# A change to a kernel

A Trainium2 kernel in Tile. Each change is traced through the code before it is run; then its result is given, and at the end why.

## The inputs

From the reference program:

~~~python
D_MODEL = 1024
BATCH = 1
SEQ = 512
DEPTH = 1
MEM_LEN = 256
HEAD_DIM = 64
ATTN_WIDTH = D_MODEL // 2
N_Q_HEADS = ATTN_WIDTH // HEAD_DIM
N_KV_HEADS = N_Q_HEADS // 4
Q_PER_KV = N_Q_HEADS // N_KV_HEADS
WINDOW = 128
BLOCK = 128
CONV_CH = D_MODEL // 4
CONV_WIDTH = 31
MEM_WIDTH = D_MODEL // 4
N_MEM_HEADS = MEM_WIDTH // HEAD_DIM
MIX_WIDTH = ATTN_WIDTH + CONV_CH + MEM_WIDTH
ROPE_THETA = 500000.0
ROPE_DIM = HEAD_DIM // 4
D_FF = 256 * math.ceil(8 * D_MODEL / 3 / 256)
EPS = 1e-6
Q_COLS = N_Q_HEADS * HEAD_DIM
KV_COLS = N_KV_HEADS * HEAD_DIM
GLU_COLS = 2 * CONV_CH
MQ_COLS = N_MEM_HEADS * HEAD_DIM
IN_COLS = Q_COLS + 2 * KV_COLS + GLU_COLS + MQ_COLS
SPLITS = [Q_COLS, Q_COLS + KV_COLS, Q_COLS + 2 * KV_COLS, Q_COLS + 2 * KV_COLS + GLU_COLS]
kernel_name = "hymba_conformer_swa_sink_memory_layer"
_drawn_inputs = setup_inputs
def setup_inputs(seed: int = 0) -> dict:
    key = jax.random.key(seed)
    ks = jax.random.split(key, 32)
    f32 = jnp.float32
    def w(k, shape, fan_in):
        return jax.random.normal(k, shape, f32) * (fan_in ** -0.5)
    def gain(k, shape):
        return 1.0 + 0.05 * jax.random.normal(k, shape, f32)
    L = DEPTH
    start = jax.random.randint(ks[2], (BATCH, 1), 0, 1024, dtype=jnp.int32)
    positions = start + jnp.arange(SEQ, dtype=jnp.int32)[None, :]
    return {
        "x": jax.random.normal(ks[0], (BATCH, SEQ, D_MODEL), f32),
        "mem": jax.random.normal(ks[1], (BATCH, MEM_LEN, D_MODEL), f32),
        "positions": positions,
        "g_ffn1": gain(ks[3], (L, D_MODEL)),
        "w_ffn1_gate": w(ks[4], (L, D_MODEL, D_FF), D_MODEL),
        "w_ffn1_up": w(ks[5], (L, D_MODEL, D_FF), D_MODEL),
        "w_ffn1_down": w(ks[6], (L, D_FF, D_MODEL), D_FF),
        "g_mix": gain(ks[7], (L, D_MODEL)),
        "w_in": w(ks[8], (L, D_MODEL, IN_COLS), D_MODEL),
        "g_q": gain(ks[9], (L, HEAD_DIM)),
        "g_k": gain(ks[10], (L, HEAD_DIM)),
        "sinks": 0.5 * jax.random.normal(ks[11], (L, N_Q_HEADS), f32),
        "w_dw": w(ks[12], (L, CONV_WIDTH, CONV_CH), CONV_WIDTH),
        "b_dw": 0.02 * jax.random.normal(ks[13], (L, CONV_CH), f32),
        "g_conv_ln": gain(ks[14], (L, CONV_CH)),
        "b_conv_ln": 0.02 * jax.random.normal(ks[15], (L, CONV_CH), f32),
        "g_mem": gain(ks[16], (L, D_MODEL)),
        "w_mem_kv": w(ks[17], (L, D_MODEL, 2 * MQ_COLS), D_MODEL),
        "g_mq": gain(ks[18], (L, HEAD_DIM)),
        "g_mk": gain(ks[19], (L, HEAD_DIM)),
        "w_out": w(ks[20], (L, MIX_WIDTH, D_MODEL), MIX_WIDTH),
        "g_ffn2": gain(ks[21], (L, D_MODEL)),
        "w_ffn2_gate": w(ks[22], (L, D_MODEL, D_FF), D_MODEL),
        "w_ffn2_up": w(ks[23], (L, D_MODEL, D_FF), D_MODEL),
        "w_ffn2_down": w(ks[24], (L, D_FF, D_MODEL), D_FF),
    }
def setup_inputs(seed=0):
    import zlib
    import numpy as np
    out = dict(_drawn_inputs(seed))
    spreads = {}
    factors = {'g_ffn1': 2.764,
     'g_mix': 3.065,
     'g_q': 8.0,
     'g_k': 8.0,
     'sinks': 200.0,
     'b_dw': 19.486,
     'g_conv_ln': 15.702,
     'b_conv_ln': 41.492,
     'g_mem': 8.0,
     'g_mq': 8.0,
     'g_mk': 8.0,
     'g_ffn2': 2.888}
    for name, (base, spread) in spreads.items():
        noise = np.random.default_rng([zlib.crc32(name.encode()), seed]).standard_normal(out[name].shape)
        drawn = base * np.exp(spread * noise) if base else spread * noise
        out[name] = __import__('jax').numpy.asarray(drawn.astype(out[name].dtype))
    for name, factor in factors.items():
        out[name] = (out[name] * factor).astype(out[name].dtype)
    return out
~~~

## The kernel

This version passes the check below. Parts that the changes do not touch are left out, as marked.

~~~python
import math
from contextlib import ExitStack
import numpy as np
import concourse.bass as bass
import concourse.tile as tile
from concourse import mybir
F32 = mybir.dt.float32
F32R = mybir.dt.float32r
BF16 = mybir.dt.bfloat16
I32 = mybir.dt.int32
AF = mybir.ActivationFunctionType
ALU = mybir.AluOpType
AX = mybir.AxisListType
P = 128
T = 512
KT = 8
NF = 22
NB = 4
ML = 256
HD = 64
# ... lines 21 to 23 left out
C_G1, C_GM, C_G2, C_GMEM = 0, 8, 16, 24
# ... lines 25 to 29 left out
C_N = C_INVF + 1
STARTS = [[0], [1], [2, 3], [4, 5], [6, 7]]
# ... lines 32 to 34 left out
scoresM10 turnM00 turnM01 softM10 c softM11 weightsM1 facK c valuesM0 normK turnV c ropeK c turnM10 turnM11
pS0 ropeS0 pS1 sumA valuesM1 facA ropeS1 c c pS2 c scoresS01 c scoresS00 softS00 softS01 c weightsS0 ropeS2
pS3 scoresS10 softS10 c scoresS11 sumB facB turnS00 turnS01 softS11 scoresS20 c weightsS1 c out0_01 c c c
valuesS0 turnS10 scoresS21 out1_01 softS20 out1_2 ropeS3 softS21 c c turnS11 weightsS2 valuesS1 scoresS30
turnS20 out0_2 scoresS31 softS31 turnS21 softS30 out2_0123 out1_3 weightsS3 c out0_3 valuesS2 out3_0123 c
ln_mean ln_square turnS30 ln_var out4_0123 c turnS31 out5_0123 valuesS3 ln_swish
# ... lines 41 to 83 stand in the diff
        self.nc.vector.tensor_tensor(lo[:, c], raw[:, c], hi[:, c].bitcast(F32), op=ALU.subtract)
    def next(self):
# ... lines 86 to 93 stand in the diff
    keep = ctx.enter_context(tc.tile_pool(name="keep", bufs=1))
    wpool = ctx.enter_context(tc.tile_pool(name="wpool", bufs=1))
    tmp = ctx.enter_context(tc.tile_pool(name="tmp", bufs=1))
    psum = ctx.enter_context(tc.tile_pool(name="psum", bufs=1, space=bass.MemoryType.PSUM))
    uid = [0]
    def nm(s):
        uid[0] += 1
        return f"{s}_{uid[0]}"
    def mm_bank():
        return psum.tile([P, T], F32, tag="mm", name=nm("mm"), bufs=4)
    def sc_bank():
        return psum.tile([P, T], F32, tag="sc", name=nm("sc"), bufs=2)
    def tp_bank():
        return psum.tile([P, T], F32, tag="tp", name=nm("tp"), bufs=2)
    def work():
# ... lines 109 to 150 stand in the diff
    wact = small(4)
    DVE.memset(wact, 0.0)
    ACT.activation(wact, wact, AF.Silu)
    wps = tp_bank()
    for i in range(N_WARM):
        PE.matmul(wps, warm[:, :P], warm, start=True, stop=True)
    W.split_to(2)
    for ks in STARTS:
        nc.sync.dma_start(x[:, ks[0] : ks[-1] + 1], a["xT"][:, ks[0] : ks[-1] + 1])
        for i in range(2):
# ... lines 161 to 167 stand in the diff
    DVE.memset(pair, 0.0)
    DVE.memset(pair[0:64, 0:1], 1.0)
    DVE.memset(pair[64:128, 1:2], 1.0)
    avg = keep.tile([P, P], F32, name="avg")
    DVE.memset(avg, 1.0 / 256.0)
    rb = keep.tile([P, T], F32, name="rb")
    rtok = keep.tile([P, NB], F32, name="rtok")
    rtok2 = keep.tile([P, NB], F32, name="rtok2")
    def rsqrt(out, v, shape):
        n = int(np.prod(shape[1:]))
        h = small(n)[:, :n]
        yy = small(n)[:, :n]
        if len(shape) == 3:
            h = h.rearrange("p (a b) -> p a b", b=shape[2])
            yy = yy.rearrange("p (a b) -> p a b", b=shape[2])
        DVE.tensor_scalar(out.bitcast(I32), v.bitcast(I32), -0.5, float(0x5F3759DF), op0=ALU.mult, op1=ALU.add)
        DVE.tensor_scalar(h, v, -0.5, None, op0=ALU.mult)
        for _ in range(3):
            DVE.tensor_tensor(yy, out, out, op=ALU.mult)
            DVE.tensor_tensor(yy, yy, h, op=ALU.mult)
            DVE.scalar_tensor_tensor(out, yy, 1.5, out, op0=ALU.add, op1=ALU.mult)
    def mm3(ps, wh, wl, ks, hi, lo, first, last, woff=0):
        for i, k in enumerate(ks):
            w = slice((k - woff) * P, (k - woff + 1) * P)
# ... lines 192 to 203 stand in the diff
        def add(self, d, on_pool=False):
            sq = work() if d else tmp.tile([P, T], F32, tag="sqsum", name=nm("sqsum"), bufs=1)
            if on_pool:
                POOL.tensor_tensor(sq, x[:, d], x[:, d], op=ALU.mult)
            else:
                ACT.activation(sq, x[:, d], AF.Square)
            if d == 0:
                self.sum = sq
            elif d < KT - 1:
                POOL.tensor_tensor(self.sum, self.sum, sq, op=ALU.add)
            else:
                DVE.tensor_tensor(self.sum, self.sum, sq, op=ALU.add)
        def stats(self):
            self.ps = tp_bank()
            for b in range(NB):
                PE.matmul(self.ps[:, b : b + 1], self.sum[:, b * P : (b + 1) * P], ones, start=True, stop=True)
            v = small(NB)
            DVE.tensor_scalar(v, self.ps[:, :NB], 1.0 / 1024.0, EPS, op0=ALU.mult, op1=ALU.add)
            rsqrt(rtok, v, (P, NB))
            self.bc = work()
            DVE.tensor_copy(
                self.bc.rearrange("p (b m) -> p b m", b=NB), rtok.unsqueeze(2).to_broadcast([P, NB, P])
            )
        def spread(self):
            ps = tp_bank()
            for b in range(NB):
# ... lines 230 to 297 stand in the diff
        scaled_split(ks[0], C_G1)
        for i in range(2):
            W.split_piece(i, slice(ks[0] * P, (ks[-1] + 1) * P))
        for k in ks[1:]:
            scaled_split(k, C_G1)
    W.split_to(3)
    for k in range(KT):
        norm.add(k, on_pool=k < 4)
    mk = keep.tile([P, 2, ML], F32, name="mk")
    mv = keep.tile([P, 2, ML], F32, name="mv")
    cosb = keep.tile([P, T], F32, name="cosb")
    sinb = keep.tile([P, T], F32, name="sinb")
# ... lines 310 to 331 stand in the diff
                    g = par[:, C_GMEM + k : C_GMEM + k + 1]
                    r = raw[:, r0 + j * ML : r0 + (j + 1) * ML]
                    s = slice(j * ML, (j + 1) * ML)
                    ACT.activation(hi[:, s], r, AF.Identity, scale=g)
                    DVE.scalar_tensor_tensor(lo[:, s], r, g, hi[:, s].bitcast(F32), op0=ALU.mult, op1=ALU.subtract)
# ... lines 337 to 343 stand in the diff
        def sums():
            tot = st["tot"]
            ssum = tp_bank()
            for b in range(2):
                for j in range(2):
                    PE.matmul(ssum[:, b : b + 1], tot[:, j * ML + b * P : j * ML + (b + 1) * P], ones, start=j == 0, stop=j == 1)
            v = small(2)
            DVE.tensor_scalar(v, ssum[:, :2], 1.0 / 1024.0, EPS, op0=ALU.mult, op1=ALU.add)
            rm = keep.tile([P, 2], F32, name="rm")
            rsqrt(rm, v, (P, 2))
            st.update(rm=rm)
        def part1():
            mh, ml, rm = st["mh"], st["ml"], st["rm"]
            hk = lambda k: mh[k // 2][:, (k % 2) * ML : (k % 2 + 1) * ML]
            lk = lambda k: ml[k // 2][:, (k % 2) * ML : (k % 2 + 1) * ML]
            kps = mm_bank()
            stat = tp_bank()
            for t in range(2):
                wh, wl = W.next()
                mm3(kps[:, t * ML : (t + 1) * ML], wh, wl, range(8), hk, lk, True, True)
            sq = work()
            ACT.activation(sq, kps, AF.Square)
            ACT.activation(mk.rearrange("p t m -> p (t m)"), kps, AF.Identity, scale=par[:, C_GMK : C_GMK + 1])
            vps = mm_bank()
            for c in range(2):
                wh, wl = W.next()
                st[f"v{c}"] = (wh, wl)
            for b in range(2):
                o = vps[:, b * ML : (b + 1) * ML]
                for c in range(2):
                    wh, wl = st[f"v{c}"]
# ... lines 375 to 383 left out
            for t in range(2):
                for b in range(2):
                    c = (t * 2 + b) * 2
                    PE.matmul(stat[:, c : c + 2], sq[:, t * ML + b * P : t * ML + (b + 1) * P], pair, start=True, stop=True)
# ... lines 388 to 390 left out
            v3 = v.rearrange("p (t bh) -> p t bh", t=2)
# ... lines 392 to 395 left out
            DVE.tensor_scalar(v, v, EPS, None, op0=ALU.add)
# ... lines 397 to 401 left out
            bc = work()
            DVE.tensor_copy(bc.rearrange("p (c m) -> p c m", c=8), f.unsqueeze(2).to_broadcast([P, 8, HD]))
            st["bc"] = bc
        def part2():
            ps = tp_bank()
            for i in range(4):
                s = slice(i * P, (i + 1) * P)
# ... lines 409 to 419 stand in the diff
        A1, A2 = 6.25, 17.0 / 512.0
        rest = TWO_PI - A1 - A2
        q = 2.0 ** -22
        A3 = round(rest / q) * q
        A4 = rest - A3
        B1 = 6.28125
        rest = TWO_PI - B1
# ... lines 427 to 432 stand in the diff
        DVE.tensor_scalar(k1, ang, 1.0 / (TWO_PI * 4096.0), MAGIC, op0=ALU.mult, op1=ALU.add)
        DVE.tensor_scalar(k1, k1, MAGIC, 4096.0, op0=ALU.subtract, op1=ALU.mult)
        for c in (A1, A2, A3):
            DVE.scalar_tensor_tensor(ang, k1, -c, ang, op0=ALU.mult, op1=ALU.add)
        DVE.scalar_tensor_tensor(u, k1, -A4, ang, op0=ALU.mult, op1=ALU.add)
        DVE.tensor_scalar(k2, u, 1.0 / TWO_PI, MAGIC, op0=ALU.mult, op1=ALU.add)
        DVE.tensor_scalar(k2, k2, MAGIC, None, op0=ALU.subtract)
        for c in (B1, B2, B3):
            DVE.scalar_tensor_tensor(ang, k2, -c, ang, op0=ALU.mult, op1=ALU.add)
        DVE.scalar_tensor_tensor(ang, k1, -A4, ang, op0=ALU.mult, op1=ALU.add)
        DVE.tensor_scalar(ang, ang, 3.1415925, -3.1415925, op0=ALU.min, op1=ALU.max)
        ACT.activation(sinb, ang, AF.Sin)
        ACT.activation(k1, ang, AF.Abs)
# ... lines 446 to 468 stand in the diff
    par, ident, x, rb, rtok, rtok2 = (e[n] for n in ("par", "ident", "x", "rb", "rtok", "rtok2"))
    ones, pair, avg, mk, mv, cosb, sinb = (e[n] for n in ("ones", "pair", "avg", "mk", "mv", "cosb", "sinb"))
# ... lines 471 to 478 stand in the diff
    vtok = mix.tile([P, NB, P], F32, name="vtok")
    for i in range(2):
        POOL.memset(pad[:, i, 0:30], 0.0)
    def qtile():
        return mix.tile([P, T], F32, tag="q", name=nm("q"), bufs=4)
    def ptile():
        return mix.tile([P, 2, ML], F32, tag="p", name=nm("p"), bufs=8)
    def pttile():
        return mix.tile([P, T], F32, tag="pt", name=nm("pt"), bufs=8)
    def proj():
        wh, wl = W.next()
        ps = mm_bank()
        mm3(ps, wh, wl, range(8), xhk, xlk, True, True)
        return ps
    def glu(i, ps_a, ps_g):
        t = work()
        DVE.tensor_tensor(t, ps_g, rb, op=ALU.mult)
        ACT.activation(t, t, AF.Sigmoid)
        t2 = work()
        DVE.tensor_tensor(t2, ps_a, rb, op=ALU.mult)
        DVE.tensor_tensor(pad[:, i, 30 : 30 + T], t2, t, op=ALU.mult)
    def taps():
        w = lambda i, j: par[:, C_WDW + i * TAPS + j : C_WDW + i * TAPS + j + 1]
# ... lines 502 to 512 left out
        for _ in range(n):
# ... lines 514 to 517 left out
        ACT.activation(raw, ps, AF.Identity, scale=par[:, gcol : gcol + 1])
        return sq
    def head_sums(sqs):
        st = tp_bank()
# ... lines 522 to 547 left out
        POOL.tensor_tensor(s, s, sinb, op=ALU.mult)
        DVE.tensor_tensor(u, q, cosb, op=ALU.mult)
        DVE.tensor_tensor(q, u, s, op=ALU.add)
    class Attend:
        def __init__(self, q, fac, nfac, kt, vt, windowed, t):
            self.q, self.fac, self.nfac, self.kt, self.vt, self.win, self.t = q, fac, nfac, kt, vt, windowed, t
            self.p, self.pt, self.banks = {}, {}, {}
            self.den = mix.tile([P, NB * 2], F32, tag="den", name=nm("den"), bufs=3)
            self.neg = mix.tile([P, NB * 2], F32, tag="neg", name=nm("neg"), bufs=3)
        def cols(self, n):
            return slice(P, 2 * P) if self.win and n == 0 else slice(0, 2 * P)
        def scores(self, j):
# ... lines 560 to 563 left out
            for i in range(2):
                n = 2 * j + i
                c = self.cols(n)
                for h in range(2):
                    rows = slice(h * HD, (h + 1) * HD)
                    ks = slice((n - 1) * P + c.start, (n - 1) * P + c.stop) if self.win else slice(0, ML)
# ... lines 570 to 573 left out
        def soft(self, j):
# ... lines 575 to 585 left out
            for h in range(2):
                ps = self.banks[j][h].rearrange("p (n k) -> p n k", n=2)
# ... lines 588 to 615 left out
        def turn(self, h):
            if self.win:
                slots = [(0, 0), (1, 0), (1, 1), (2, 1), (2, 2), (3, 2), (3, 3)]
                groups = [slots[:4], slots[4:]]
            else:
                groups = [[(n, b) for n in range(NB)] for b in range(2)]
            for g in groups:
                ps = tp_bank()
# ... lines 624 to 628 left out
                ACT.copy(s[:, :w], ps[:, :w])
                for i, (n, b) in enumerate(g):
                    self.pt[h, n, b] = (s, i)
        def values(self, yt):
            ps = tp_bank()
            if self.win:
                for n in range(NB):
                    for b in ([n - 1, n] if n else [0]):
                        for h in range(2):
                            s, i = self.pt[h, n, b]
                            PE.matmul(
                                ps[h * HD : (h + 1) * HD, n * P : (n + 1) * P], self.vt[:, b, h * HD : (h + 1) * HD],
                                s[:, i * P : (i + 1) * P], start=b == max(n - 1, 0), stop=b == n, skip_group_check=True,
                            )
            else:
                for b in range(2):
                    for h in range(2):
                        hh = (2 * self.t + h) * HD
                        s, _ = self.pt[h, 0, b]
                        PE.matmul(
                            ps[h * HD : (h + 1) * HD, :], self.vt[:, b, hh : hh + HD], s,
                            start=b == 0, stop=b == 1, skip_group_check=True,
# ... lines 651 to 658 stand in the diff
    mm3(ps_g, *h_g, range(7), xhk, xlk, True, False)
    mm3(ps_a, *h_a, [7], xhk, xlk, False, True)
    mm3(ps_g, *h_g, [7], xhk, xlk, False, True)
    norm.stats()
    DVE.tensor_tensor(rtok2, rtok, rtok, op=ALU.mult)
    ps_a1 = proj()
    norm.spread()
# ... lines 666 to 669 left out
    def project(name):
        ps = proj()
        if name == "V":
            v["vraw"] = work()
            ACT.copy(v["vraw"], ps)
        elif name == "K":
            v["sqK"] = head_stats(ps, kT, C_GK)
        else:
            v[name] = qtile()
            v["sq" + name] = head_stats(ps, v[name], C_GMQ if name[0] == "M" else C_GQ)
    def sums(name, *tiles):
        v["st" + name] = head_sums([v["sq" + t] for t in tiles])
    def factors(name, *tiles):
# ... lines 683 to 687 left out
        for i, t in enumerate(tiles):
            c = slice(8 * i, 8 * i + 8)
# ... lines 690 to 694 left out
    def key_factor():
        kfac = mix.tile([P, 8], F32, name="kfac")
        head_factor(v["stK"], 1, kfac, 1.0)
        v["kbc"] = work()
        DVE.tensor_copy(v["kbc"].rearrange("p (c m) -> p c m", c=8), kfac.unsqueeze(2).to_broadcast([P, 8, HD]))
    def transposed(src):
        ps = tp_bank()
        for b in range(NB):
            s = slice(b * P, (b + 1) * P)
            PE.transpose(ps[:, s], src[:, s], ident)
        return ps
    def key_norm():
        DVE.tensor_tensor(kT, kT, transposed(v["kbc"]), op=ALU.mult)
    def value_turn():
        DVE.tensor_tensor(
# ... lines 710 to 717 stand in the diff
        if d not in wa:
            wa[d] = W.next()
            banks[d] = mm_bank() if d < 4 else sc_bank()
        mm3(banks[d], *wa[d], ks, yhk, ylk, ks[0] == 0, False)
    def ln_mean():
        pump(TAPS)
        both = work()
        DVE.tensor_tensor(both, conv[:, 0], conv[:, 1], op=ALU.add)
        mean = tp_bank()
        PE.matmul(mean, avg, both, start=True, stop=True)
        for i in range(2):
            DVE.tensor_tensor(conv[:, i], conv[:, i], mean, op=ALU.subtract)
    def ln_square():
        v["csq"] = []
        for i in range(2):
            s = work()
            ACT.activation(s, conv[:, i], AF.Square)
            v["csq"].append(s)
        DVE.tensor_tensor(s, v["csq"][0], s, op=ALU.add)
    def ln_var():
        vs = tp_bank()
        for b in range(NB):
            PE.matmul(vs[:, b : b + 1], v["csq"][1][:, b * P : (b + 1) * P], ones, start=True, stop=True)
# ... lines 741 to 746 left out
    def ln_swish():
        ps = transposed(v["lbc"])
# ... lines 749 to 774 left out
        for ks in ("01", "2", "3", "0123"):
# ... lines 776 to 786 left out
    for d in range(6):
        mm3(banks[d], *wc[d // 4], [6, 7], yhk, ylk, False, True, woff=6 - 2 * (d % 4))
        finish(d)
    for d in range(6, KT):
        banks[d] = mm_bank()
        mm3(banks[d], *W.next(), range(6), yhk, ylk, True, False)
        mm3(banks[d], *wc[1], [6, 7], yhk, ylk, False, True, woff=6 - 2 * (d % 4))
        finish(d)
    return nxt
def _gate_up(g, u):
    return np.ascontiguousarray(
        np.stack([w[0].reshape(KT, P, NF, P).transpose(2, 1, 0, 3) for w in (g, u)], axis=1)
    )
def _columns(w):
    k, n = w.shape
    return np.ascontiguousarray(w.reshape(k // P, P, n // P, P).transpose(2, 1, 0, 3))
def _head_pairs(w):
    return w.reshape(w.shape[0], 2, 4, HD).transpose(0, 2, 1, 3).reshape(w.shape[0], 512)
def _layout(i):
    i = {k: np.asarray(v) for k, v in i.items()}
    out = {}
    out["xT"] = np.ascontiguousarray(i["x"][0].T.reshape(KT, P, T).transpose(1, 0, 2))
    out["memT"] = np.ascontiguousarray(i["mem"][0].T.reshape(KT, P, ML).transpose(1, 0, 2))
# ... lines 810 to 817 stand in the diff
    tiles = {"K": k, "V": v}
    tiles.update({f"M{t}": mq[:, t * P : (t + 1) * P] for t in range(2)})
    tiles.update({f"S{t}": q[:, t * P : (t + 1) * P] for t in range(4)})
    cols = [u[:, 0:128], u[:, 256:384], u[:, 128:256], u[:, 384:512]] + [tiles[t] for t in TILES]
    out["win"] = _columns(np.concatenate(cols, axis=1))
    w = i["w_mem_kv"][0]
    out["wmk"] = _columns(w[:, :256])
    out["wmv"] = np.ascontiguousarray(w[:, 256:].reshape(KT, P, 256).transpose(1, 0, 2))
    w = i["w_out"][0]
    r = np.concatenate([w[768:], _head_pairs(w[:512].T).T, w[512:768]], axis=0)
    two = lambda m: np.ascontiguousarray(m.reshape(2, P, KT, P).transpose(1, 2, 0, 3))
    out["wout_a"] = _columns(r[:512, :768])
    out["wout_b"] = two(r[512:768])
    out["wout_c"] = two(r[768:])
    out["wout_z"] = _columns(r[:768, 768:])
    par = np.zeros((P, C_N), np.float32)
    for c, n in ((C_G1, "g_ffn1"), (C_GM, "g_mix"), (C_G2, "g_ffn2"), (C_GMEM, "g_mem")):
        par[:, c : c + KT] = i[n][0].reshape(KT, P).T
    for c, n in ((C_GQ, "g_q"), (C_GK, "g_k"), (C_GMQ, "g_mq"), (C_GMK, "g_mk")):
        par[:, c] = np.tile(i[n][0], 2)
    for c, n in ((C_BDW, "b_dw"), (C_GLN, "g_conv_ln"), (C_BLN, "b_conv_ln")):
        par[:, c : c + 2] = i[n][0].reshape(2, P).T
    wd = i["w_dw"][0]
# ... lines 841 to 866 left out
~~~

## The check

Each version is built for the chip and then run in the instruction-level simulator with its race detector on. The run must end, and the outputs must be finite and agree with the reference within bounds. A version can fail by a data race, a semaphore race, a deadlock, NaN or inf, wrong values, a read of memory that it has not written, or a refusal by the build. The simulator fills memory that was never written with NaN and refuses most reads of bytes that still belong to an earlier tile. Tile gives a tile its slot at its first write; tiles of one tag take their slots in the order in which the code first writes them, while other ready work may be reordered; a deadlock over slots is found when the kernel is built.

## Change 1, to the kernel above

~~~diff
--- before.py
+++ after.py
@@ -41,43 +41,79 @@
 """.split()
 TILES = [s[1:] for s in ORDER if s[0] == "p"]
 ON_DVE = [(0,), (1, 3), (1, 3), (2, 3), (1, 3), (1, 3)]
-DOWN_CUTS = [(0, 8), (8, 16), (16, 22)]
+ROUNDS = [(0, 4), (4, 8), (8, 12), (12, 16), (16, 20), (20, 22)]
+N_DIRECT = 3
+N_ACT = 20
+SUM_BUFS = 3
+MEM_F = 17
+B_Q1, B_Q2, B_T3, B_T4, B_21, B_22, B_11 = range(7)
 class Weights:
-    def __init__(self, nc, pool, chunks, dma_ahead, conv_ahead, bufs):
-        self.nc, self.pool, self.chunks = nc, pool, chunks
+    def __init__(self, nc, pool, dma_ahead, conv_ahead, bufs):
+        self.nc, self.pool = nc, pool
         self.dma_ahead, self.conv_ahead, self.bufs = dma_ahead, conv_ahead, bufs
-        self.raw, self.split, self.piece = {}, {}, {}
+        self.loads, self.items = [], []
+        self.raw, self.after, self.split, self.piece = {}, {}, {}, {}
+        self.sums = {}
+        self.extra = None
         self.by_hand = 2
         self.loaded = self.done = self.at = 0
+    def add(self, ap):
+        self.loads.append(ap)
+        i = len(self.loads) - 1
+        self.items.append((i, ap.shape[1], "w", lambda: self.raw[i]))
+    def add_pair(self, gate, up):
+        self.loads += [gate, up]
+        i = len(self.loads) - 2
+        self.after[i + 1] = lambda: self.make_sums(i)
+        self.items.append((i, 1024, "w", lambda: self.raw[i]))
+        self.items.append((i + 1, 1024, "w", lambda: self.sums[i][0]))
+        self.items.append((i + 1, 1024, "w", lambda: self.sums[i][1]))
+        self.items.append((i + 1, 512, "v", lambda: self.raw[i + 1][:, 512:]))
+    def make_sums(self, i):
+        nc = self.nc
+        g, u = self.raw[i], self.raw[i + 1]
+        s12 = self.extra.tile([P, 1024], F32, tag="sum", name=f"s12_{i}", bufs=SUM_BUFS)
+        s43 = self.extra.tile([P, 1024], F32, tag="sum", name=f"s43_{i}", bufs=SUM_BUFS)
+        l, r = slice(0, 512), slice(512, 1024)
+        nc.vector.tensor_tensor(s12[:, l], u[:, l], u[:, r], op=ALU.add)
+        nc.vector.tensor_tensor(s12[:, r], g[:, l], s12[:, l], op=ALU.add)
+        nc.vector.tensor_tensor(s43[:, l], g[:, r], s12[:, r], op=ALU.add)
+        nc.gpsimd.tensor_tensor(s43[:, r], g[:, l], u[:, l], op=ALU.add)
+        self.sums[i] = (s12, s43)
     def load_to(self, n):
-        while self.loaded < min(n, len(self.chunks)):
+        while self.loaded < min(n, len(self.loads)):
             i = self.loaded
-            ap = self.chunks[i]
-            cols = ap.shape[1]
+            ap = self.loads[i]
             raw = self.pool.tile([P, 1024], F32, tag="wraw", name=f"wraw{i}", bufs=self.bufs[0])
-            self.raw[i] = (raw, cols)
+            self.raw[i] = raw
             if i >= self.by_hand:
-                self.nc.sync.dma_start(raw[:, :cols], ap)
+                self.nc.sync.dma_start(raw[:, : ap.shape[1]], ap)
             self.loaded += 1
     def split_to(self, n):
         nc = self.nc
-        while self.done < min(n, len(self.chunks)):
+        while self.done < min(n, len(self.items)):
             i = self.done
-            self.load_to(i + 1)
-            raw, cols = self.raw.pop(i)
-            hi = self.pool.tile([P, 1024], F32R, tag="whi", name=f"whi{i}", bufs=self.bufs[1])
-            lo = self.pool.tile([P, 1024], F32R, tag="wlo", name=f"wlo{i}", bufs=self.bufs[2])
+            need, cols, tag, src = self.items[i]
+            self.load_to(need + 1)
+            if need in self.after:
+                self.after.pop(need)()
+            pool = self.pool if tag == "w" else self.extra
+            width = 1024 if tag == "w" else 512
+            bufs = self.bufs[1:] if tag == "w" else (1, 1)
+            hi = pool.tile([P, width], F32R, tag=tag + "hi", name=f"{tag}hi{i}", bufs=bufs[0])
+            lo = pool.tile([P, width], F32R, tag=tag + "lo", name=f"{tag}lo{i}", bufs=bufs[1])
             if i < self.by_hand:
-                self.piece[i] = (raw, hi, lo)
+                self.piece[i] = (src(), hi, lo)
             else:
+                raw = src()
                 nc.scalar.copy(hi[:, :cols], raw[:, :cols])
                 nc.vector.tensor_tensor(lo[:, :cols], raw[:, :cols], hi[:, :cols].bitcast(F32), op=ALU.subtract)
-            self.split[i] = (hi, lo, cols)
+            self.split[i] = (hi, lo)
             self.done += 1
             if i >= self.by_hand:
-                self.load_to(i + 1 + self.dma_ahead)
+                self.load_to(need + 1 + self.dma_ahead)
     def load_piece(self, i, c):
-        self.nc.sync.dma_start(self.piece[i][0][:, c], self.chunks[i][:, c])
+        self.nc.sync.dma_start(self.piece[i][0][:, c], self.loads[i][:, c])
     def split_piece(self, i, c):
         raw, hi, lo = self.piece[i]
         self.nc.scalar.copy(hi[:, c], raw[:, c])
@@ -86,8 +122,14 @@
         i = self.at
         self.at += 1
         self.split_to(i + 1 + self.conv_ahead)
-        hi, lo, cols = self.split.pop(i)
-        return hi, lo
+        return self.split.pop(i)
+def per_load(r):
+    return 8 // (ROUNDS[r][1] - ROUNDS[r][0])
+def groups(r, i, n):
+    if r < 0:
+        return range(0)
+    m = KT // per_load(r)
+    return range(i * m // n, (i + 1) * m // n)
 def layer(tc, ctx, a):
     nc = tc.nc
     PE, ACT, DVE, POOL = nc.tensor, nc.scalar, nc.vector, nc.gpsimd
@@ -109,42 +151,44 @@
         return tmp.tile([P, T], F32, tag="t", name=nm("t"), bufs=5)
     def small(n):
         return tmp.tile([P, n], F32, tag=f"s{n}", name=nm("s"), bufs=6)
-    chunks = []
-    wgu1 = a["wgu1"]
-    wgu2 = a["wgu2"]
-    def gu(w, f, j):
-        return w[f, j].rearrange("p k m -> p (k m)")
-    for f in range(NF):
-        for j in range(2):
-            chunks.append(gu(wgu1, f, j))
-        if f == 7:
-            for t in range(2):
-                chunks.append(a["wmk"][t].rearrange("p k m -> p (k m)"))
-            for c in range(2):
-                chunks.append(a["wmv"][:, 4 * c : 4 * c + 4].rearrange("p k m -> p (k m)"))
-    for d in range(KT):
-        for lo, hi in DOWN_CUTS:
-            chunks.append(a["wd1"][d, :, lo:hi].rearrange("p k m -> p (k m)"))
+    W = Weights(nc, wpool, dma_ahead=3, conv_ahead=2, bufs=(4, 3, 3))
+    def flat(w):
+        return w.rearrange("p k m -> p (k m)")
+    def ffn_weights(n, memory):
+        gu, down = a[f"wgu{n}"], {}
+        for r, (lo, hi) in enumerate(ROUNDS):
+            for f in range(lo, hi):
+                if f < N_DIRECT:
+                    W.add(flat(gu[f, 0]))
+                    W.add(flat(gu[f, 1]))
+                else:
+                    W.add_pair(flat(gu[f, 0]), flat(gu[f, 1]))
+                if memory and f == MEM_F:
+                    for t in range(2):
+                        W.add(flat(a["wmk"][t]))
+                    for c in range(2):
+                        W.add(flat(a["wmv"][:, 4 * c : 4 * c + 4]))
+                for g in groups(r - 1, f - lo, hi - lo):
+                    W.add(a[f"wd{n}_{r - 1}"][g])
+        for g in groups(len(ROUNDS) - 1, 0, 1):
+            W.add(a[f"wd{n}_{len(ROUNDS) - 1}"][g])
+    ffn_weights(1, True)
     for t in range(12):
-        chunks.append(a["win"][t].rearrange("p k m -> p (k m)"))
+        W.add(flat(a["win"][t]))
     for d in range(6):
-        chunks.append(a["wout_a"][d].rearrange("p k m -> p (k m)"))
+        W.add(flat(a["wout_a"][d]))
     for n, lo, hi in (("b", 0, 4), ("b", 4, 6), ("c", 0, 4), ("c", 4, 8)):
-        chunks.append(a["wout_" + n][:, lo:hi].rearrange("p d k m -> p (d k m)"))
+        W.add(a["wout_" + n][:, lo:hi].rearrange("p d k m -> p (d k m)"))
     for d in range(6, KT):
-        chunks.append(a["wout_z"][d - 6].rearrange("p k m -> p (k m)"))
-    for f in range(NF):
-        for j in range(2):
-            chunks.append(gu(wgu2, f, j))
-    for d in range(KT):
-        for lo, hi in DOWN_CUTS:
-            chunks.append(a["wd2"][d, :, lo:hi].rearrange("p k m -> p (k m)"))
-    W = Weights(nc, wpool, chunks, dma_ahead=3, conv_ahead=1, bufs=(4, 3, 3))
+        W.add(flat(a["wout_z"][d - 6]))
+    ffn_weights(2, False)
     par = keep.tile([P, C_N], F32, name="par")
     ident = keep.tile([P, P], F32, name="ident")
     x = keep.tile([P, KT, T], F32, name="x")
-    xh = keep.tile([P, KT, T], F32R, name="xh")
-    xl = keep.tile([P, KT, T], F32R, name="xl")
+    act = ctx.enter_context(tc.tile_pool(name="act", bufs=1))
+    xh, xl = {}, {}
+    def atile(name, dtype=F32R):
+        return act.tile([P, T], dtype, tag="h", name=nm(name), bufs=N_ACT)
     nc.scalar.dma_start(par, a["par"])
     warm = tmp.tile([P, T], BF16, tag="t", name="warm", bufs=5)
     DVE.memset(warm, 0.0)
@@ -161,7 +205,6 @@
             W.load_piece(i, slice(ks[0] * P, (ks[-1] + 1) * P))
     W.load_to(4)
     nc.scalar.dma_start(ident, a["ident"])
-    posi = keep.tile([P, T], I32, name="posi")
     ones = keep.tile([P, 1], F32, name="ones")
     DVE.memset(ones, 1.0)
     pair = keep.tile([P, 2], F32, name="pair")
@@ -192,12 +235,13 @@
             PE.matmul(ps, wh[:, w], hi(k), start=first and i == 0, stop=False)
             PE.matmul(ps, wh[:, w], lo(k), start=False, stop=False)
             PE.matmul(ps, wl[:, w], hi(k), start=False, stop=last and i == len(ks) - 1)
-    xhk = lambda k: xh[:, k]
-    xlk = lambda k: xl[:, k]
+    xhk = lambda k: xh[k]
+    xlk = lambda k: xl[k]
     def scaled_split(d, gcol):
         g = par[:, gcol + d : gcol + d + 1]
-        ACT.activation(xh[:, d], x[:, d], AF.Identity, scale=g)
-        DVE.scalar_tensor_tensor(xl[:, d], x[:, d], g, xh[:, d].bitcast(F32), op0=ALU.mult, op1=ALU.subtract)
+        xh[d], xl[d] = atile("xh"), atile("xl")
+        ACT.activation(xh[d], x[:, d], AF.Identity, scale=g)
+        DVE.scalar_tensor_tensor(xl[d], x[:, d], g, xh[d].bitcast(F32), op0=ALU.mult, op1=ALU.subtract)
     class Norm:
         def __init__(self):
             self.sum = None
@@ -230,68 +274,136 @@
                 s = slice(b * P, (b + 1) * P)
                 PE.transpose(ps[:, s], self.bc[:, s], ident)
             DVE.tensor_copy(rb, ps)
-    def ffn(hpool, norm, first, late, hooks, next_gain, last):
+    def ffn(pool, norm, first, gain, hooks, next_gain, last):
         h_hi = [None] * NF
         h_lo = [None] * NF
+        W.extra = pool
+        bh, bl = {}, {}
+        def hidden(f, t):
+            h_hi[f], h_lo[f] = atile("hh"), atile("hl")
+            ACT.copy(h_hi[f], t)
+            DVE.tensor_tensor(h_lo[f], t, h_hi[f].bitcast(F32), op=ALU.subtract)
         def evac(f, g, u):
             t1 = work()
             DVE.tensor_tensor(t1, g, rb, op=ALU.mult)
             ACT.activation(t1, t1, AF.Silu)
             t2 = work()
-            DVE.tensor_tensor(t2, u, t1, op=ALU.mult)
-            h_hi[f] = hpool.tile([P, T], F32R, tag="h", name=nm("hh"), bufs=2 * NF)
-            h_lo[f] = hpool.tile([P, T], F32R, tag="h", name=nm("hl"), bufs=2 * NF)
-            ACT.copy(h_hi[f], t2)
-            DVE.tensor_tensor(h_lo[f], t2, h_hi[f].bitcast(F32), op=ALU.subtract)
-        held = None
-        for f in range(NF):
-            g, u = (sc_bank(), sc_bank()) if f % 3 == 2 else (mm_bank(), mm_bank())
-            gh, gl = W.next()
-            if f == 0:
-                uh, ul = W.next()
-                for ks in first:
-                    mm3(g, gh, gl, ks, xhk, xlk, ks[0] == 0, ks[-1] == 7)
-                    mm3(u, uh, ul, ks, xhk, xlk, ks[0] == 0, ks[-1] == 7)
-                if not late:
-                    norm.stats()
-                held = (g, u)
-                continue
-            mm3(g, gh, gl, range(8), xhk, xlk, True, True)
-            if f == 1:
-                if late:
-                    norm.stats()
+            DVE.tensor_tensor(t2, u, rb, op=ALU.mult)
+            DVE.tensor_tensor(t2, t2, t1, op=ALU.mult)
+            hidden(f, t2)
+        def blocks(k):
+            raw = pool.tile([P, 4, 256], F32, tag="sum", name=nm("braw"), bufs=SUM_BUFS)
+            made = pool.tile([P, 4, 256], F32, tag="sum", name=nm("bmade"), bufs=SUM_BUFS)
+            flat_raw = raw.rearrange("p a b -> p (a b)")
+            for i, d in enumerate((k + 4, k)):
+                DVE.scalar_tensor_tensor(
+                    flat_raw[:, i * T : (i + 1) * T], x[:, d], par[:, gain + d : gain + d + 1], rb, op0=ALU.mult, op1=ALU.mult
+                )
+            b21, b22, b11, b12 = (raw[:, i] for i in range(4))
+            POOL.tensor_tensor(made[:, B_T3], b22, b12, op=ALU.subtract)
+            POOL.tensor_tensor(made[:, B_Q1], b11, b12, op=ALU.subtract)
+            DVE.scalar_tensor_tensor(made[:, B_Q2], made[:, B_T3], -1.0, b11, op0=ALU.mult, op1=ALU.subtract)
+            POOL.tensor_tensor(made[:, B_T4], b21, made[:, B_Q2], op=ALU.add)
+            bh[k] = pool.tile([P, 7, 256], F32R, tag="bh", name=nm("bh"), bufs=4)
+            bl[k] = pool.tile([P, 7, 256], F32R, tag="bl", name=nm("bl"), bufs=4)
+            for part, src in ((slice(4, 7), raw[:, 0:3]), (slice(0, 4), made)):
+                ACT.copy(bh[k][:, part], src)
+                DVE.tensor_tensor(bl[k][:, part], src, bh[k][:, part].bitcast(F32), op=ALU.subtract)
+        def product(ps, w, woff, block, first):
+            wh, wl = w
+            for k in range(4):
+                c = slice(woff + k * P, woff + (k + 1) * P)
+                one, end = first and k == 0, k == 3
+                PE.matmul(ps, wh[:, c], bh[k][:, block], start=one, stop=False, skip_group_check=not first)
+                PE.matmul(ps, wh[:, c], bl[k][:, block], start=False, stop=False, skip_group_check=not first)
+                PE.matmul(ps, wl[:, c], bh[k][:, block], start=False, stop=end, skip_group_check=not first)
+        def kept(src, scale=1.0):
+            s = pool.tile([P, 256], F32, tag="kept", name=nm("kept"), bufs=6)
+            ACT.activation(s, src, AF.Copy, scale=scale)
+            return s
+        def fast(f):
+            l, r = slice(0, 256), slice(256, 512)
+            b, e = mm_bank()[:, l], mm_bank()[:, l]
+            d, c = sc_bank()[:, l], sc_bank()[:, l]
+            g, u = work(), work()
+            w0 = W.next()
+            product(b, w0, 0, B_11, True)
+            s1 = kept(b)
+            w1 = W.next()
+            product(e, w1, 0, B_Q1, True)
+            s5 = kept(e, -1.0)
+            product(d, w0, 512, B_21, True)
+            DVE.tensor_tensor(g[:, l], d, s1, op=ALU.add)
+            product(b, w1, 512, B_Q2, False)
+            s2 = kept(b)
+            w2 = W.next()
+            product(e, w2, 0, B_22, False)
+            DVE.tensor_tensor(g[:, r], e, s2, op=ALU.add)
+            ACT.activation(g, g, AF.Silu)
+            w3 = W.next()
+            product(c, w3, 0, B_T4, True)
+            s4 = kept(c)
+            product(b, w2, 512, B_T3, False)
+            DVE.tensor_tensor(u[:, l], s4, b, op=ALU.subtract)
+            DVE.tensor_tensor(u[:, r], s5, b, op=ALU.subtract)
+            DVE.tensor_tensor(u, u, g, op=ALU.mult)
+            hidden(f, u)
+        def down(r, gs, nxt):
+            lo, hi = ROUNDS[r]
+            end = r == len(ROUNDS) - 1
+            for g in gs:
+                wh, wl = W.next()
+                for j in range(per_load(r)):
+                    d = g * per_load(r) + j
+                    cut = last and end and d == KT - 1
+                    for t0, t1 in [(0, T // 2), (T // 2, T)] if cut else [(0, T)]:
+                        ps = mm_bank()[:, : t1 - t0]
+                        mm3(
+                            ps, wh, wl, range(lo, hi), lambda k: h_hi[k][:, t0:t1], lambda k: h_lo[k][:, t0:t1],
+                            True, True, woff=lo - j * (hi - lo),
+                        )
+                        xd = x[:, d, t0:t1]
+                        o = work()[:, : t1 - t0] if last and end else xd
+                        DVE.scalar_tensor_tensor(o, ps, 0.5, xd, op0=ALU.mult, op1=ALU.add)
+                        if last and end:
+                            nc.sync.dma_start(a["out"][d, :, t0:t1], o)
+                    if end and not last:
+                        nxt.add(d)
+                        scaled_split(d, next_gain)
+        held = []
+        nxt = Norm()
+        for r, (lo, hi) in enumerate(ROUNDS):
+            for f in range(lo, hi):
+                if f >= N_DIRECT:
+                    fast(f)
                 else:
-                    norm.spread()
-                    evac(0, *held)
-            uh, ul = W.next()
-            mm3(u, uh, ul, range(8), xhk, xlk, True, True)
-            if f == 1 and late:
-                norm.spread()
-                evac(0, *held)
-            evac(f, g, u)
-            for hook in hooks.get(f, ()):
-                hook()
-        nxt = Norm()
-        for d in range(KT):
-            cuts = [W.next() for _ in DOWN_CUTS] if last and d == KT - 1 else None
-            for t0, t1 in [(0, T)] if cuts is None else [(0, T // 2), (T // 2, T)]:
-                ps = mm_bank()[:, : t1 - t0]
-                for c, (lo, hi) in enumerate(DOWN_CUTS):
-                    wh, wl = W.next() if cuts is None else cuts[c]
-                    mm3(
-                        ps, wh, wl, range(lo, hi), lambda k: h_hi[k][:, t0:t1], lambda k: h_lo[k][:, t0:t1],
-                        lo == 0, hi == NF, woff=lo,
-                    )
-                o = work()[:, : t1 - t0]
-                xd = x[:, d, t0:t1]
-                DVE.scalar_tensor_tensor(o, ps, 0.5, rb[:, t0:t1], op0=ALU.mult, op1=ALU.mult)
-                if not last:
-                    DVE.tensor_tensor(xd, o, xd, op=ALU.add)
-                    nxt.add(d)
-                    scaled_split(d, next_gain)
-                else:
-                    DVE.tensor_tensor(o, o, xd, op=ALU.add)
-                    nc.sync.dma_start(a["out"][d, :, t0:t1], o)
+                    g, u = (sc_bank(), sc_bank()) if f % 3 == 2 else (mm_bank(), mm_bank())
+                    gh, gl = W.next()
+                    if f == 0:
+                        uh, ul = W.next()
+                        for ks in first:
+                            mm3(g, gh, gl, ks, xhk, xlk, ks[0] == 0, ks[-1] == 7)
+                            mm3(u, uh, ul, ks, xhk, xlk, ks[0] == 0, ks[-1] == 7)
+                        norm.stats()
+                        held.append((g, u))
+                    else:
+                        mm3(g, gh, gl, range(8), xhk, xlk, True, True)
+                        if f == 1:
+                            norm.spread()
+                            blocks(0)
+                            evac(0, *held.pop())
+                            blocks(1)
+                        uh, ul = W.next()
+                        mm3(u, uh, ul, range(8), xhk, xlk, True, True)
+                        if f == 1:
+                            blocks(2)
+                        evac(f, g, u)
+                        if f == 1:
+                            blocks(3)
+                for hook in hooks.get(f, ()):
+                    hook()
+                down(r - 1, groups(r - 1, f - lo, hi - lo), nxt)
+        down(len(ROUNDS) - 1, groups(len(ROUNDS) - 1, 0, 1), nxt)
         return nxt
     norm = Norm()
     for ks in STARTS:
@@ -310,22 +422,18 @@
     maskb = keep.tile([P, 2, T], BF16, name="maskb")
     identb = keep.tile([P, P], BF16, name="identb")
     nsink = keep.tile([P, 8], F32, name="nsink")
-    def memory(hpool):
+    def memory():
         st = {}
-        def part0():
-            mh, ml, raws = [], [], []
-            for c in range(2):
-                raw = wpool.tile([P, 1024], F32, tag="wraw", name=nm("mraw"), bufs=4)
-                nc.scalar.dma_start(raw, a["memT"][:, 4 * c : 4 * c + 4].rearrange("p k m -> p (k m)"))
-                raws.append(raw)
-            st.update(mh=mh, ml=ml, raws=raws)
+        def load(c):
+            raw = work()
+            nc.scalar.dma_start(raw, a["memT"][:, 2 * c : 2 * c + 2].rearrange("p k m -> p (k m)"))
+            st["raw", c] = raw
         def piece(c):
-                mh, ml = st["mh"], st["ml"]
-                raw = st["raws"][c // 2]
-                hi = hpool.tile([P, T], F32R, tag="h", name=nm("mh"), bufs=2 * NF)
-                lo = hpool.tile([P, T], F32R, tag="h", name=nm("ml"), bufs=2 * NF)
+                mh, ml = st.setdefault("mh", []), st.setdefault("ml", [])
+                raw = st["raw", c]
+                hi, lo = atile("mh"), atile("ml")
                 sq = work()
-                r0 = (c % 2) * T
+                r0 = 0
                 ACT.activation(sq, raw[:, r0 : r0 + T], AF.Square)
                 for j in range(2):
                     k = 2 * c + j
@@ -337,7 +445,7 @@
                 mh.append(hi)
                 ml.append(lo)
                 if c == 0:
-                    st["tot"] = keep.tile([P, T], F32, name="mtot")
+                    st["tot"] = tmp.tile([P, T], F32, tag="sqsum", name="mtot", bufs=1)
                     POOL.tensor_copy(st["tot"], sq)
                 else:
                     POOL.tensor_tensor(st["tot"], st["tot"], sq, op=ALU.add)
@@ -409,11 +517,7 @@
                 PE.transpose(ps[:, s], st["bc"][:, s], ident)
             m = mk.rearrange("p t m -> p (t m)")
             DVE.tensor_tensor(m, m, ps, op=ALU.mult)
-        return part0, piece, sums, part1, part2
-    maskf = keep.tile([P, 256], F32, name="maskf")
-    def late_inputs():
-        nc.scalar.dma_start(posi, a["pos"])
-        nc.scalar.dma_start(maskf[:, :256], a["mask"])
+        return load, piece, sums, part1, part2
     def rotary():
         MAGIC = 12582912.0
         TWO_PI = 2.0 * math.pi
@@ -427,6 +531,8 @@
         q = 2.0 ** -21
         B2 = round(rest / q) * q
         B3 = rest - B2
+        posi = tmp.tile([P, T], I32, tag="t", name="posi", bufs=5)
+        nc.scalar.dma_start(posi, a["pos"])
         ang, k1, u, k2 = work(), work(), work(), work()
         DVE.tensor_copy(ang, posi)
         DVE.tensor_scalar(ang, ang, par[:, C_INVF : C_INVF + 1], None, op0=ALU.mult)
@@ -446,23 +552,25 @@
         DVE.tensor_scalar(k1, k1, -1.0, math.pi / 2, op0=ALU.mult, op1=ALU.add)
         ACT.activation(cosb, k1, AF.Sin)
     def consts():
-        pc = maskf[:, :256]
+        pc = work()[:, :256]
+        nc.scalar.dma_start(pc, a["mask"])
         DVE.tensor_copy(maskb[:, :, 0:256], pc.unsqueeze(1).to_broadcast([P, 2, 256]))
         DVE.tensor_copy(maskb[:, :, 256:512], pc.unsqueeze(1).to_broadcast([P, 2, 256]))
         DVE.memset(maskb[:, 0, 0:128], -1e30)
         DVE.tensor_copy(identb, ident)
         DVE.tensor_scalar(nsink, par[:, C_SINK : C_SINK + 8], -1.0, None, op0=ALU.mult)
-    with tc.tile_pool(name="h1", bufs=1) as hpool:
-        p0, piece, sums, p1, p2 = memory(hpool)
-        hooks = {1: [p0, late_inputs], 6: [sums], 7: [p1], 8: [p2], 10: [rotary], 11: [consts]}
-        for c in range(4):
-            hooks.setdefault(2 + c, []).append(lambda c=c: piece(c))
-        norm = ffn(hpool, norm, STARTS, True, hooks, C_GM, False)
+    load, piece, sums, p1, p2 = memory()
+    hooks = {5: [rotary], 6: [consts]}
+    hooks[MEM_F - 3] = [lambda: load(0), lambda: load(1)]
+    hooks[MEM_F - 2] = [lambda: piece(0), lambda: piece(1), lambda: load(2), lambda: load(3)]
+    hooks[MEM_F - 1] = [lambda: piece(2), lambda: piece(3), sums]
+    hooks[MEM_F], hooks[MEM_F + 1] = [p1], [p2]
+    with tc.tile_pool(name="fast1", bufs=1) as pool:
+        norm = ffn(pool, norm, STARTS, C_G1, hooks, C_GM, False)
     with tc.tile_pool(name="mix", bufs=1) as mix:
-        if True:
-            norm = mixing(tc, nc, a, mix, W, norm, locals())
-    with tc.tile_pool(name="h2", bufs=1) as hpool:
-        ffn(hpool, norm, [[0, 1, 2, 3, 4, 5, 6], [7]], False, {}, None, True)
+        norm = mixing(tc, nc, a, mix, W, norm, locals())
+    with tc.tile_pool(name="fast2", bufs=1) as pool:
+        ffn(pool, norm, [[0, 1, 2, 3, 4, 5, 6], [7]], C_G2, {}, None, True)
 def mixing(tc, nc, a, mix, W, norm, e):
     PE, ACT, DVE, POOL = nc.tensor, nc.scalar, nc.vector, nc.gpsimd
     mm_bank, sc_bank, tp_bank, work, small = (e[n] for n in ("mm_bank", "sc_bank", "tp_bank", "work", "small"))
@@ -471,8 +579,10 @@
     maskb, identb, nsink = (e[n] for n in ("maskb", "identb", "nsink"))
     mm3, xhk, xlk, rsqrt, nm = (e[n] for n in ("mm3", "xhk", "xlk", "rsqrt", "nm"))
     scaled_split, Norm = e["scaled_split"], e["Norm"]
-    yh = mix.tile([P, KT, T], F32R, name="yh")
-    yl = mix.tile([P, KT, T], F32R, name="yl")
+    atile = e["atile"]
+    spare = (N_ACT - 2 * KT) // 2
+    yh = [atile("yh") if k < spare else mix.tile([P, T], F32R, name=f"yh{k}") for k in range(KT)]
+    yl = [atile("yl") if k < spare else mix.tile([P, T], F32R, name=f"yl{k}") for k in range(KT)]
     pad = mix.tile([P, 2, T + 32], F32, name="pad")
     conv = mix.tile([P, 2, T], F32, name="conv")
     kT = mix.tile([P, T], F32, name="kT")
@@ -651,8 +761,8 @@
                         )
             put_y(yt, ps)
     def put_y(i, src):
-        ACT.copy(yh[:, i], src)
-        DVE.tensor_tensor(yl[:, i], src, yh[:, i].bitcast(F32), op=ALU.subtract)
+        ACT.copy(yh[i], src)
+        DVE.tensor_tensor(yl[i], src, yh[i].bitcast(F32), op=ALU.subtract)
     h_a, h_g = W.next(), W.next()
     ps_a, ps_g = mm_bank(), mm_bank()
     mm3(ps_a, *h_a, range(7), xhk, xlk, True, False)
@@ -710,8 +820,8 @@
             vtok, transposed(v["vraw"]).rearrange("p (b m) -> p b m", b=NB),
             rtok.unsqueeze(2).to_broadcast([P, NB, P]), op=ALU.mult,
         )
-    yhk = lambda k: yh[:, k]
-    ylk = lambda k: yl[:, k]
+    yhk = lambda k: yh[k]
+    ylk = lambda k: yl[k]
     nxt = Norm()
     wa, banks = {}, {}
     def out_a(d, *ks):
@@ -810,8 +920,12 @@
     out["pos"] = np.ascontiguousarray(np.broadcast_to(i["positions"][0][None, :], (P, T)))
     out["wgu1"] = _gate_up(i["w_ffn1_gate"], i["w_ffn1_up"])
     out["wgu2"] = _gate_up(i["w_ffn2_gate"], i["w_ffn2_up"])
-    out["wd1"] = _columns(i["w_ffn1_down"][0])
-    out["wd2"] = _columns(i["w_ffn2_down"][0])
+    for n in (1, 2):
+        for r, (lo, hi) in enumerate(ROUNDS):
+            w = _columns(i[f"w_ffn{n}_down"][0][lo * P : hi * P])
+            m = per_load(r)
+            w = w.reshape(KT // m, m, P, (hi - lo) * P).transpose(0, 2, 1, 3)
+            out[f"wd{n}_{r}"] = np.ascontiguousarray(w.reshape(KT // m, P, -1))
     w = i["w_in"][0]
     q, k, v, u, mq = np.split(w, [512, 640, 768, 1280], axis=1)
     q = _head_pairs(q)
~~~

### Trace

1. Hunks in order.
- `Weights`: `add_pair`, `make_sums`; new tags "sum" (4 KiB, 3 slots), "vhi"/"vlo" (1 slot) in `extra`; `conv_ahead` 1 to 2; "wraw" 4, "whi"/"wlo" 3.
- Weight list: `f<3` direct, pairs after, down weights per round, memory weights at f=17.
- `xh`, `xl`, hidden, `mh`/`ml` and two `yh`/`yl` pairs share tag "h", 20 slots.
- `ffn`: `blocks`, `product`, `kept`, `fast`, `down`; banks "mm" (4), "sc" (2); `x` updated in place.
- `memory`, `posi`, mask move to tag "t" (5 slots); `mtot` to "sqsum".
- Hooks at f=5, 6, 14 to 18; layout `wd{n}_{r}`.

2. SBUF per partition. Does it fit? wpool 10×4 = 40 KiB; act 20×2 = 40; tmp about 12.5; keep: x 16, ident 0.5, avg 0.5, rb 2, mk/mv 4, cos/sin 4, maskb 2, identb 0.25, small rest, about 30. `fast1`: sum 12, v 4, bh and bl 4×7 each = 56, kept 6, total 78. The sum is about 201 KiB against about 208 usable. `mix` gives up 8 KiB of `yh`/`yl` while `xh`/`xl` leave keep (−32) and act adds 40, so that phase is level.

3. Algebra of `fast`. With g=[A11|A12] and u=[A21|A22] over k halves, `make_sums` gives s12=[S1=A21+A22 | S2=A11+S1], s43=[A12+S2 | A11+A21]. `blocks` puts `x[:, k+4]` first, so raw=[b21,b22,b11,b12]; slice 4:7 maps to B_21, B_22, B_11 = 4, 5, 6. T3=b22−b12, Q1=b11−b12, Q2=−T3−b11, T4=b21+Q2.
- b=A11·b11 (s1); d=A12·b21; g left = sum, correct.
- e=S1·Q1, s5=−S1·Q1; b gains S2·Q2 (s2); e gains (A12+S2)·b22.
- g right: S1 terms give S1(b11−b12+b12−b22−b11+b22)=0; A11 terms b11+b12−b22−b11+b22=b12; plus A12·b22, correct.
- b gains (A11+A21)·T3; A11 terms cancel, so b=S1·Q2+A21·T3.
- u left = A22(b21+Q2)−b = A22·b21 − A21(Q2+T3) = A22·b21+A21·b11.
- u right = −S1(Q1+Q2) − A21·T3 = S1·b22 − A21(b22−b12) = A22·b22+A21·b12.
All four quadrants match. `rb` enters once in `blocks` or `evac` and leaves `down`.

4. PSUM. `b`, `e`, `d`, `c` are separate tiles, so no `start=True` clears another group's bits. The Trainium skill, "PSUM — Partial Sum Buffer", states that a synchronised mid-group read is allowed and bits stay set until the next first matmul, so `first=False` products add. Each DVE op has one PSUM input. POOL operands in `blocks` are all SBUF.

5. Down indices. Round 0: `per_load`=2, d=2g+j, `woff=lo−4j` gives columns (k−lo+4j)·128, matching the layout. Round 5: `per_load`=4, 2 groups, offset 2j. `groups(4,0,2)`=0,1 and `groups(4,1,2)`=2,3. `blocks` reads `x` at f=1, before `down(0)` writes it at f=4.

6. Split slots with `conv_ahead=2`. In `fast` the "whi" tiles are released in the order of their first writes, so a new one waits for the tile three back. At `w2 = W.next()` in `fast(f)` the split of item +4 takes w0's slot, already released; at `w3` item +5 takes w1's slot, whose last product is issued earlier. At f=0 `uh` splits item 3 before item 0's matmuls are written, but those need only by-hand pieces. `vhi` of f+1 waits on `product(c, w3...)` of f, issued earlier.

7. Tag "sum", 3 slots, in FFN1. Items: f0 0,1; f1 2,3; f2 4,5; f3 6 to 9. `make_sums` fires at item 7, reached by `next()` at i=5, after `blocks(3)`. `blocks(k)` holds raw and made together; raw(k+1) takes the third slot and made(k+1) waits for raw(k), whose readers do not depend on it. For pairs, s43 of f+1 waits for s12 of f, released by its split. "wraw": g is freed by its split and the sums, u by item 9; loads ahead wait, with no reverse dependence.

8. `W.extra` before FFN2. Lookahead at the last mixing `next()` splits two direct items; `extra` is first used at item 7, after `W.extra = pool`.

9. Tag "h" in FFN1, f=0 to 3. 16 slots hold `xh`/`xl` until f=2's up `mm3`. h0, h1 take the last 4; h2 waits for f=2's matmuls, which need no "h" slot. From then: at f=r·4+3, previous round 8 tiles live until its last `down`, current 8, so 16.

10. Tag "h" with memory. f=15: h12 to h15 (8), h8 to h11 (8) until `down` after the hooks, `piece(0)`, `piece(1)` add 4: 20. f=16: h12 to h15, h16, mh/ml 8: 18. f=17: h17 makes 20, `p1` then frees 8. f=19 peaks at 16. Last round: `down(5)`; h20, h21 hold 4, new `xh`/`xl` need 16: 20. In mixing `xh`/`xl` 16 plus `spare`=2 pairs gives 20. In `finish` (lines left out) new `xh` use slots freed after the projections, with `yh`/`yl` holding 4: 20.

11. f=14: g, u, raw0, raw1; `down` takes no `work()` before the last round. `piece(1)` sq, raw2, raw3 follow as g15, u15, raw0 free. f=16 repeats the pattern. In `rotary`, posi plus ang, k1, u, k2 is 5, and posi is freed by `tensor_copy(ang, posi)`; g5, u5 release without them. `fast(6)` can then take slots that `rotary` frees on its way, such as those of `posi` and `u`. Each DMA into raw, posi and pc precedes its first read.

12. "sqsum", 1 slot. The first norm sum is released by `norm.stats()` at f=0; `mtot` lives f=15 to 16 until `sums`; `nxt.add(0)` comes in `down(5)`. The order has no overlap.

13. "kept", 6 slots: four per f, all read within `fast`. "mm": b and e live, `down` banks after; `p1` takes kps and vps: at most 4. At f=1, g0, u0, g1, u1 fill 4, with `evac(0)` depending on `spread` in "tp".

14. Precision. Weight sums and block differences are formed in fp32 before the hi/lo split; cancellation grows error by a small factor over the three-term product. `ACT.activation(s, src, AF.Copy, scale=-1.0)` uses an immediate scale with PSUM input and SBUF output, a legal pairing. `ACT.copy(bh[k][:, part], src)` has matching 3-D shapes, [P,3,256] and [P,4,256]. All seven blocks are written before `fast(3)`.

15. Weighing. No fault follows from the printed lines. The tightest places are the "h" count, exactly 20 at f=15, f=17 and `down(5)`, closed by `N_ACT = 20` and by `p1` freeing the memory tiles before h18, and SBUF at about 201 KiB. The riskiest new access is accumulation into `b` after `kept(b)`, closed by `start=one` being false, `skip_group_check=not first` and the bank being its own tile. The forecast is a pass, with a slot deadlock at build as the likeliest alternative.

Verdict before the run: it passes the check (chance of passing: 66 in 100).

### Result

The version passed the check.

## Why change 1 passed

A near version deadlocked:

~~~text
DeadlockException: Deadlock detected!
Tile ml_292_3036 (needed by I-3040, InstTensorScalarPtr from kernel.py::447) is waiting for a slot of tag 'h' of pool 'act' (bufs=20); all of that tag's slots are held by hh_206_2155, hh_220_2323, hh_234_2491, hh_248_2659, hh_266_2835, hh_286_3022, hl_207_2156, hl_221_2324, hl_235_2492, hl_249_2660, hl_267_2836, hl_287_3023, mh_268_2839, mh_271_2849, mh_288_3026, mh_291_3035, ml_269_2840, ml_272_2850, ml_289_3027, mraw_253_2669.
Tile whi87_3265 (needed by I-3267, InstTensorCopy from kernel.py::109) is waiting for a slot of tag 'whi' of pool 'wpool' (bufs=3); all of that tag's slots are held by whi84_3174, whi85_3194, whi86_3235.
[cut]
~~~

From that version to this one:

~~~diff
--- before.py
+++ after.py
@@ -46,5 +46,5 @@
 N_ACT = 20
 SUM_BUFS = 3
-MEM_F = 18
+MEM_F = 17
 B_Q1, B_Q2, B_T3, B_T4, B_21, B_22, B_11 = range(7)
 class Weights:
@@ -425,14 +425,11 @@
     def memory():
         st = {}
-        def part0():
-            mh, ml, raws = [], [], []
-            for c in range(4):
-                raw = atile("mraw", F32)
-                nc.scalar.dma_start(raw, a["memT"][:, 2 * c : 2 * c + 2].rearrange("p k m -> p (k m)"))
-                raws.append(raw)
-            st.update(mh=mh, ml=ml, raws=raws)
+        def load(c):
+            raw = work()
+            nc.scalar.dma_start(raw, a["memT"][:, 2 * c : 2 * c + 2].rearrange("p k m -> p (k m)"))
+            st["raw", c] = raw
         def piece(c):
-                mh, ml = st["mh"], st["ml"]
-                raw = st["raws"][c]
+                mh, ml = st.setdefault("mh", []), st.setdefault("ml", [])
+                raw = st["raw", c]
                 hi, lo = atile("mh"), atile("ml")
                 sq = work()
@@ -521,5 +518,5 @@
             m = mk.rearrange("p t m -> p (t m)")
             DVE.tensor_tensor(m, m, ps, op=ALU.mult)
-        return part0, piece, sums, part1, part2
+        return load, piece, sums, part1, part2
     def rotary():
         MAGIC = 12582912.0
@@ -563,7 +560,9 @@
         DVE.tensor_copy(identb, ident)
         DVE.tensor_scalar(nsink, par[:, C_SINK : C_SINK + 8], -1.0, None, op0=ALU.mult)
-    p0, piece, sums, p1, p2 = memory()
-    hooks = {5: [rotary], 6: [consts], 15: [p0], 16: [lambda: piece(0), lambda: piece(1)]}
-    hooks[17] = [lambda: piece(2), lambda: piece(3), sums]
+    load, piece, sums, p1, p2 = memory()
+    hooks = {5: [rotary], 6: [consts]}
+    hooks[MEM_F - 3] = [lambda: load(0), lambda: load(1)]
+    hooks[MEM_F - 2] = [lambda: piece(0), lambda: piece(1), lambda: load(2), lambda: load(3)]
+    hooks[MEM_F - 1] = [lambda: piece(2), lambda: piece(3), sums]
     hooks[MEM_F], hooks[MEM_F + 1] = [p1], [p2]
     with tc.tile_pool(name="fast1", bufs=1) as pool:
~~~

The tightest place is tag "h" of pool `act`, with `N_ACT = 20` slots shared by hidden, memory, `xh`/`xl` and two pairs of `yh`/`yl` tiles. The rule comes from the code and the message. A tile waits for a free slot, and the build stops when no holder can release before the waiting write.

The near version ran `piece(2)` and `piece(3)` at f=17 and took its staging from the same tag, `raw = atile("mraw", F32)`. The message lists 20 holders: six `hh` and six `hl` (likely h12 to h17), four `mh`, three `ml` and `mraw_253_2669`. `ml_292_3036` would be the 21st. The staging tile is still read by the write of `ml`, the memory tiles wait for `p1`, and the hidden tiles wait for `down` matmuls written later. With `MEM_F = 18`, items 84 to 87 count out to the four memory weights of `p1`, which stand ahead of the remaining `down` weights of round 3, so the `whi87_3265` wait follows from the `ml` wait and holds those matmuls back.

Here `raw = work()` moves staging to tag "t", and `MEM_F = 17` runs the last pieces at f=16: 8 + 2 + 8 = 18 slots. At f=17 h17 makes 20 and `p1` frees 8 before h18. At f=15 the count is 16 + 4 = 20. Neither edit was run alone, and in written order each alone passes 20: with only the staging moved, h18 makes 22 before `p1`; with only the hooks moved one trip earlier, `piece(0)` asks for a 21st slot at f=15. The deadlock gave no program; the simulator pass settles nothing about the chip.

The trace in hindsight. Step 10 decided it: its counts 20, 18 and 20 recount true. Step 2 is false at "so that phase is level": four 2 KiB tiles leave `mix` (8), `xh`/`xl` leave keep (32), `act` adds 40, which does net zero, but `posi`, `maskf` and `mtot` also leave keep, so the phase shrinks by 5 KiB. Step 10's `finish` count, step 2's keep total and step 13's `p1` banks rested on left-out lines. The result settles the doubts on SBUF space and slot deadlock at the build, and the doubt on step 14's precision in the simulator only.

To carry over. When tiles of different lifetimes are merged into one tag, or a hook is moved to another loop trip, count the live tiles of that tag at each trip, staging tiles included, and confirm that at each peak some holder releases without needing a new slot.
